# A change to a kernel

A Trainium2 kernel in Tile. Each change is traced through the code before it is run; then its result is given, and at the end why.

## The inputs

From the reference program:

~~~python
D_MODEL = 1024
BATCH = 1
SEQ = 256
DEPTH = 2
CTX_LEN = 256
GRID_W = 64
N_HEADS = 8
QK_NOPE_DIM = 128
QK_ROPE_DIM = 64
V_HEAD_DIM = 128
Q_LORA_RANK = 256
KV_LORA_RANK = 256
ROPE_BASE = 10000.0
Q_BLOCK = 128
MLA_SCALE = (QK_NOPE_DIM + QK_ROPE_DIM) ** -0.5
MLA_WIDTH = N_HEADS * V_HEAD_DIM
S5_WIDTH = 1024
S5_GROUP = 16
S5_GROUPS = S5_WIDTH // S5_GROUP
S5_STATE = 64
DT_MIN = 1e-3
DT_MAX = 1e-1
D_FF = 2816
FFN_RESIDUAL_WEIGHT = 0.5
N_ADA = 9
EPS = 1e-6
IN_SPLITS = (Q_LORA_RANK, KV_LORA_RANK, QK_ROPE_DIM, S5_WIDTH, D_MODEL)
IN_COLS = Q_LORA_RANK + KV_LORA_RANK + QK_ROPE_DIM + S5_WIDTH + 2 * D_MODEL
kernel_name = "hybrid_mla_s5_macaron_dit"
~~~

The reference program's inputs, by name, type and shape:

~~~text
x: float32 [1, 256, 1024]
c: float32 [1, 1024]
ctx: float32 [1, 256, 1024]
c_ctx: float32 [1024]
ada_w: float32 [2, 1024, 9216]
ada_b: float32 [2, 9216]
norm_pre: float32 [2, 3, 1024]
norm_post: float32 [2, 3, 1024]
ffn_w_gate: float32 [2, 2, 1024, 2816]
ffn_w_up: float32 [2, 2, 1024, 2816]
ffn_w_down: float32 [2, 2, 2816, 1024]
w_in: float32 [2, 1024, 3648]
q_norm: float32 [2, 256]
w_uq: float32 [2, 256, 1536]
kv_norm: float32 [2, 256]
w_ukv: float32 [2, 256, 2048]
w_o_mla: float32 [2, 1024, 1024]
s5_a_re: float32 [2, 2, 64, 64]
s5_a_im: float32 [2, 2, 64, 64]
s5_log_dt: float32 [2, 2, 64]
s5_b_re: float32 [2, 2, 64, 64, 16]
s5_b_im: float32 [2, 2, 64, 64, 16]
s5_c_re: float32 [2, 2, 64, 16, 64]
s5_c_im: float32 [2, 2, 64, 16, 64]
s5_d: float32 [2, 1024]
glu_w: float32 [2, 1024, 1024]
glu_b: float32 [2, 1024]
w_o_s5: float32 [2, 1024, 1024]
w_out: float32 [2, 1024, 1024]
~~~

## The kernel

This version passes the check below. Parts that the changes do not touch are left out, as marked.

~~~python
import heapq
from collections import defaultdict, deque
from contextlib import ExitStack, contextmanager
import numpy as np
import concourse.bass as bass
import concourse.tile as tile
from concourse import mybir
F32 = mybir.dt.float32
F32R = mybir.dt.float32r
I32 = mybir.dt.int32
AF = mybir.ActivationFunctionType
ALU = mybir.AluOpType
PSUM = bass.MemoryType.PSUM
DRAM = bass.MemoryType.DRAM
L = 2
D = 1024
TOK = 512
NB = 8
FF_SEGS = (5, 5, 4, 4, 4)
LEAD = 4
# ... lines 21 to 32 stand in the diff
def _ap(t, extra, dims):
    return t.strided(extra, dims)
def _f(t):
    return t.bitcast(F32)
def _ffn_plan():
    segs, b0 = [], 0
    for n in FF_SEGS:
        segs.append(list(range(b0, b0 + n)))
        b0 += n
    plan = [("gu", 0, b) for b in segs[0]]
    for i in range(1, len(segs)):
        lead = segs[i][:1] if i < len(segs) - 1 else segs[i]
        plan += [("gu", i, b) for b in lead]
        plan.append(("dn", i - 1, None))
        plan += [("gu", i, b) for b in segs[i][len(lead):]]
    plan.append(("dn", len(segs) - 1, None))
    return segs, plan
class View:
    def __init__(self, root, arr, dt):
# ... lines 52 to 57 left out
    def rearrange(self, pattern, **sizes):
        left, right = pattern.split("->")
        groups, inner = [], None
        for w in left.replace("(", " ( ").replace(")", " ) ").split():
# ... lines 62 to 66 left out
            elif inner is None:
# ... lines 68 to 71 left out
        for n, st, names in zip(self.arr.shape, self.arr.strides, groups):
            known = 1
            for w in names:
                known *= sizes.get(w, 1)
            for w in reversed(names):
                k = sizes.get(w, n // known)
# ... lines 78 to 84 left out
    def to_broadcast(self, shape):
        return View(self.root, np.broadcast_to(self.arr, shape), self.dt)
    def strided(self, extra, dims):
        arr = np.lib.stride_tricks.as_strided(
            self.root.base.reshape(-1)[self.offset() + extra:], [self.arr.shape[0]] + [n for _, n in dims],
            [self.arr.strides[0]] + [st for st, _ in dims])
# ... lines 91 to 95 left out
    def extent(self):
        p, c = divmod(self.offset(), self.root.cols)
        key = c, self.arr.shape[1:], self.arr.strides[1:]
        if key not in MASKS:
            at = np.array([c])
            for n, st in zip(*key[1:]):
                at = (at[:, None] + st * np.arange(n if st else 1)).reshape(-1)
# ... lines 103 to 116 left out
class Root:
    def __init__(self, cols, dt, tag=None, name=None, held=None):
# ... lines 119 to 122 left out
        self.uses, self.left, self.live, self.until, self.users = [], 0, held is not None, 0, []
        self.groups = []
    def held(self):
        if self.tile is None:
# ... lines 127 to 130 left out
class Scratch:
    def __init__(self, ap, key):
        self.ap, self.key = ap, key
    def __getitem__(self, idx):
        key = self.key
        for i in idx if isinstance(idx, tuple) else (idx,):
            if isinstance(i, int):
                key += (i,)
            elif i.start is not None and i.stop is not None and i.stop - i.start == 512:
# ... lines 140 to 153 left out
class Engine:
    def __init__(self, rec, name, code):
        self.rec, self.name, self.code = rec, name, code
    def __getattr__(self, method):
        return lambda *a, **kw: self.rec.record(self, method, a, kw)
class Recorder:
    CROSS, DMA_IN, DMA_OUT = 150, 650, 1000
    LATENCY = {("PE", "PE"): 0, ("PE", "DVE"): 196, ("PE", "ACT"): 197, ("PE", "POOL"): 224, ("PE", "SP"): 190,
               ("DVE", "DVE"): 127, ("DVE", "PE"): 202, ("ACT", "ACT"): 153, ("ACT", "PE"): 230}
    SPARE = {"slot": 8}
    TABLE, TILE = 1283, 90
    TABLES = {AF.Silu: 1, AF.Sigmoid: 2, AF.Exp: 3, AF.Gelu_apprx_tanh: 4}
    def __init__(self, tc):
        self.tc = tc
        nc = tc.nc
        self.tensor, self.vector = Engine(self, "tensor", "PE"), Engine(self, "vector", "DVE")
# ... lines 170 to 174 left out
    def tag(self, name, pool, cols, bufs):
        self.tags[name] = Tag(name, pool, cols, bufs)
# ... lines 177 to 180 left out
    def lasting(self, tile, shape, dt):
# ... lines 182 to 184 left out
        return View(r, r.base.reshape(shape), dt)
    @contextmanager
    def aside(self, late, pace=0.0, lazy=False):
        old = self.shift, self.side, self.pace, self.lazy
        self.shift, self.side, self.pace, self.lazy = self.shift + late, True, pace, lazy
        yield
# ... lines 191 to 193 left out
    def cost(self, eng, method, a, kw):
        out = a[0]
        n = int(np.prod(out.shape[1:])) if isinstance(out, View) else 0
        if method == "dma_start":
            return 1038 if eng == "POOL" else 525
        if eng == "PE":
            lhs, rhs = (a[1], a[2]) if method == "matmul" else (a[1], a[2])
            passes = 1 if rhs.dt != F32 else 4 if method == "matmul" else 2
            m = max(lhs.shape[-1], 32)
            if m < 128:
                return 28 + max(n, m) * passes * m / 307.2
            return 2.5 + max(n * passes / 2.4, 53.3 * min(passes, 2) * (1 if method == "transpose" else 2))
        if eng == "ACT":
            ptr = sum(isinstance(kw.get(k), View) for k in ("bias", "scale"))
            return 155 + 0.714 * n + 60 * ptr
        if eng == "POOL":
            return 150 + 2.1 * n
        if method in ("tensor_scalar", "memset", "tensor_copy"):
# ... lines 212 to 217 stand in the diff
    def record(self, engine, method, a, kw):
        op = Op()
        op.eng, op.name = engine.code, method
        op.call = engine.name, method, a, kw
        op.dur = self.cost(engine.code, method, a, kw)
        if engine.code == "DVE":
            self.shift += self.pace * op.dur
            self.spent += self.pace * op.dur
        op.key = self.now + self.shift
        op.preds, op.succs, op.roots, op.n = {}, [], [], 0
        op.bytes = 0
        if method == "dma_start":
            v = a[0] if isinstance(a[0], View) else a[1]
            op.bytes = 4 * int(np.prod(v.shape))
            d = a[1] if isinstance(a[0], View) else a[0]
            d = d.ap if isinstance(d, Scratch) else d
            if d.ap[-1][0] != 1 or d.ap[-1][1] < 128:
                op.bytes *= 2
        views = [(v, False) for v in a[1:]] + [(v, k == "accum_out") for k, v in kw.items()] + [(a[0], True)]
# ... lines 237 to 241 left out
        if engine.code == "PE":
            starts = kw.get("start", True)
            before = a[0].root.groups
            for o in before if starts else before[:1]:
                if o is not op:
# ... lines 247 to 249 left out
        if engine.code == "ACT" and method == "activation":
            op.mode = self.TABLES.get(a[2], 0)
        elif engine.code == "PE":
            op.mode = 1 if a[1].shape[-1] <= 32 else 2
        op.lazy = self.lazy
        op.main = engine.code == "PE" and not self.side
# ... lines 256 to 259 left out
    def touch(self, op, v, write):
# ... lines 261 to 263 left out
        for u in root.uses:
            o, w, q0, q1, k = u
            over = q0 < p1 and p0 < q1 and k & m
            if over and (write or w) and o is not op:
# ... lines 268 to 272 left out
        if root.tag is not None and root not in op.roots:
# ... lines 274 to 284 left out
    def schedule(self):
        ops = self.ops
        for i, op in enumerate(ops):
# ... lines 288 to 298 left out
        for op in ops:
            for r in op.roots:
                if r.users[0] is op:
# ... lines 302 to 307 left out
        engines = ["PE", "DVE", "ACT", "POOL", "SP"]
# ... lines 309 to 318 left out
        pull = dict(dict.fromkeys(engines, 0), ACT=TABLE_PULL, PE=TILE_PULL)
        order, t, left = [], 0.0, len(ops)
        self.front = 0.0
        def retry(g, i):
            op = g.parked.pop(i, None)
            if op is not None:
                heapq.heappush(ready[op.eng], (op.key, i, op))
        def wake(g):
            if g.bufs:
                for _, i in heapq.nsmallest(6, ((op.key, i) for i, op in g.parked.items())):
                    retry(g, i)
            retry(g, self.head)
        while left:
            while releases and releases[0][0] <= t:
# ... lines 333 to 339 left out
            for e in engines:
# ... lines 341 to 344 left out
                while w and w[0][0] <= t:
                    _, k, i, op = heapq.heappop(w)
                    heapq.heappush(z if op.lazy else r, (k, i, op))
                while z and z[0][0] <= self.front:
                    heapq.heappush(r, heapq.heappop(z))
                op, aside = None, []
                while r and r[0][0] <= self.front + WINDOW:
                    k, i, o = heapq.heappop(r)
                    if op is not None and k > op.key + pull[e]:
                        aside.append((k, i, o))
                        break
                    if op is not None and o.mode not in (0, mode[e]):
                        aside.append((k, i, o))
                        continue
                    if op is None and o.mode not in (0, mode[e]):
                        lack = self.lacks(o)
                        if lack is None:
                            op = o
                        else:
                            lack.tag.parked[i] = o
                        continue
                    lack = self.lacks(o)
                    if lack is None:
                        if op is not None:
                            aside.append((op.key, op.preds, op))
                        op = o
                        break
# ... lines 372 to 378 stand in the diff
                if op is None:
                    continue
                self.allot(op, retry)
                extra = 0
                if op.mode not in (0, mode[e]):
                    extra = self.TABLE if e == "ACT" else self.TILE if op.mode == 2 else 0
                    mode[e] = op.mode
                moved = True
                left -= 1
                op.start = t
                free[e] = op.end = t + op.dur + extra
                if op.bytes:
                    dma = max(dma, op.end + self.DMA_IN + 1000 * (e == "POOL")) + op.bytes / 360.0
                    op.end = dma
                if op.main:
                    self.front = max(self.front, op.key)
                order.append(op)
                op.done = True
                if op.preds == self.head:
                    while self.head < len(ops) and ops[self.head].done:
# ... lines 399 to 406 left out
                for s in op.succs:
                    lat = self.DMA_OUT if op.bytes else self.LATENCY.get((op.eng, s.eng), self.CROSS)
# ... lines 409 to 427 left out
    def lacks(self, op):
        for r in op.roots:
            if not r.live:
                g = r.tag
                same = sum(not q.live and q.tag is g for q in op.roots)
                if len(g.bufs) < same or r.lo > self.head and (
                        g.held[self.head:r.lo].max() + same > g.size
                        or op.key > self.front + SOON and len(g.bufs) < same + self.SPARE.get(g.name, 0)
                        or op.lazy and op.key > self.front and len(g.bufs) < same + LAZY_SPARE.get(g.name, 0)):
# ... lines 437 to 448 left out
    def emit(self):
        real = lambda v: v.real() if isinstance(v, View) else v.ap if isinstance(v, Scratch) else v
        for op in self.schedule():
            engine, method, a, kw = op.call
            getattr(getattr(self.tc.nc, engine), method)(*[real(v) for v in a], **{k: real(v) for k, v in kw.items()})
class Trunk:
    def __init__(self, tc, ctx, io):
        self.rec = self.nc = Recorder(tc)
        self.io = io
        pool = lambda name, **kw: ctx.enter_context(tc.tile_pool(name=name, bufs=1, **kw))
        self.cp = pool("consts")
        self.xp = pool("resid")
        self.bp = pool("blocks")
        self.pp = pool("psum", space=PSUM)
        self.dp = pool("scratch", space=DRAM)
        self.n = 0
        self.fillers = []
        r = self.rec
        r.tag("slot", self.bp, 512, SLOTS)
        r.tag("half", self.bp, 256, HALVES)
        r.tag("row", self.bp, 128, ROWS)
        r.tag("acc", self.pp, 512, 7)
        r.tag("raw", self.bp, 512, self.RAW)
        r.tag("whi", self.bp, 512, self.SPL)
        r.tag("wlo", self.bp, 512, self.SPL)
        r.tag("adr", self.bp, 128, 2)
        r.tag("tt", self.bp, 1024, 1)
# ... lines 476 to 481 stand in the diff
    def blk(self, n=512, dt=F32, name="b"):
        if name == "rs":
            return self.rec.tile("row", 128, dt, name)[:, 0:n]
        if n <= 256 and name in TEMPS:
            return self.rec.tile("half", 256, dt, name)[:, 0:n]
        return self.rec.tile("slot", 512, dt, name)[:, 0:n]
    sblk = blk
    def sm(self, n, dt=F32, tag="sm"):
        return self.rec.tile(tag, n, dt, tag)
    def acc(self):
        return self.rec.tile("acc", 512, F32, "acc")
    aux = acc
    def add_filler(self, gen, interval, delay=0.0, late=0, pace=0.0, lazy=False):
        self.fillers.append([self.rec.now + delay, interval, gen, late, pace, lazy])
    def tick(self):
        for f in list(self.fillers):
            while f[0] <= self.rec.now:
                self.rec.spent = 0.0
                with self.rec.aside(f[0] - self.rec.now + f[3], *f[4:]):
                    d = next(f[2], 0)
# ... lines 502 to 504 left out
                f[0] += (f[1] if d is None else d) + self.rec.spent
    def drain(self, gen=None):
        for f in list(self.fillers):
            if gen is None or f[2] is gen:
                with self.rec.aside(0):
                    for _ in f[2]:
# ... lines 511 to 513 left out
    def set_stream(self, items):
        self.chunks = [(src[:, c:min(c + 512, n)], min(512, n - c), side)
                       for src, n, side in items for c in range(0, n, 512)]
        self.count = [-(-n // 512) for _, n, _ in items]
# ... lines 518 to 540 left out
    def gemm(self, out, w, rhs, u0=0):
        for k, r in enumerate(rhs):
            self.mm3(out, w, u0 + k, r, k == 0, k == len(rhs) - 1)
    def split(self, src, n=512, hi=None, lo=None, scale=None):
        hi = self.blk(n, F32R, "hi") if hi is None else hi
        lo = self.blk(n, F32R, "lo") if lo is None else lo
# ... lines 547 to 561 left out
    def rsqrt(self, v):
        nc = self.nc
        n = v.shape[-1]
        y, w, z = (self.blk(n, name="rs") for _ in range(3))
# ... lines 566 to 575 left out
    def rstd(self, r, width, n=1):
        v = self.blk(64 * n, name="rs")
        self.nc.vector.tensor_scalar(v, self.region(r, n), 1.0 / width, EPS, op0=ALU.mult, op1=ALU.add)
        return self.rsqrt(v)
    def spread(self, p, y):
        p = self.aux()[:, 0:256] if p is None else p
        for j in range(4):
            self.nc.tensor.matmul(p[:, 64 * j:64 * j + 64], self.ident[:, 32 * j:32 * j + 1].to_broadcast([128, 128]),
                                  y, start=True, stop=True)
        return p
    def squares(self, src):
        q = self.blk(256, name="sq")
        self.nc.scalar.activation(self.flat(q) if len(src.shape) == 3 else q, src, AF.Square)
        return q
    def close(self, l, s, i, h, po, fast, last=False):
# ... lines 591 to 596 left out
        xy = self.blk(256, name="sq")
        e = self.nc.vector if fast else self.nc.gpsimd
        e.tensor_tensor(self.flat(xy), self.part(self.x[i][:], h), po, op=ALU.mult)
        self.stat(3 * h + 1, G2[:, c:c + 1].to_broadcast([128, 32]), q)
        self.stat(3 * h + 2, G[:, c:c + 1].to_broadcast([128, 32]), xy)
    ADA_AHEAD = 4
    def ada_gen(self, units):
        nc = self.nc
        halves = [(l, m, h) for l, m in units for h in range(2)]
        halves[1:3] = halves[2], halves[1]
        pieces = [(*x, kt) for x in halves for kt in range(8)]
        tiles = {}
        nxt = 0
        def load(upto):
            nonlocal nxt
            while nxt < min(upto, len(pieces)):
                l, m, h, kt = pieces[nxt]
                w = self.rec.tile("slot", 512, F32, "aw")
                c = m * 1024 + h * 512
                nc.sync.dma_start(w, self.io["ada_w"][l, kt * 128:(kt + 1) * 128, c:c + 512])
                tiles[nxt] = w
                nxt += 1
        tail = []
        def finish(l, m, h, row):
            tp = self.aux()[:, 0:128]
            nc.tensor.transpose(tp, row, self.ident)
            c = m * 8 + h * 4
            nc.vector.tensor_tensor(_ap(self.mods[l], c * 2, [[2, 4], [1, 2]]), _ap(tp, 0, [[32, 4], [1, 2]]),
                                    _ap(self.adab, l * 72 + c, [[1, 4], [0, 2]]), op=ALU.add)
            if h == 1:
                self.have[l, m] = True
        for i, (l, m, h, kt) in enumerate(pieces):
            load(i + 1)
            if kt == 2 and tail:
                finish(*tail.pop())
            c = 0
            w = tiles.pop(i)
            for j in range(4):
                nc.tensor.matmul(self.misc[32 * j:32 * j + 32, c:c + 128], self.silu[:, kt, :],
                                 w[:, j * 128:(j + 1) * 128], start=False, stop=False, skip_group_check=True)
            if kt == 7:
                row = self.sm(128, tag="adr")
                nc.scalar.activation(row, self.misc[:, c:c + 128], AF.Copy)
                nc.scalar.activation(self.misc[:, c:c + 128], self.zeros, AF.Copy)
                tail.append((l, m, h, row))
# ... lines 642 to 653 stand in the diff
        o = A.rearrange("p (b r) -> p b r", r=2)
        for b in (slice(0, 4), slice(4, 8)):
            nc.vector.tensor_scalar(o[:, b], v[:, b], 1.0, None, op0=ALU.add)
            nc.vector.tensor_tensor(o[:, b], o[:, b], g[:, b], op=ALU.mult)
# ... lines 658 to 665 stand in the diff
        o = G.rearrange("p (b r) -> p b r", r=2)
        nc.vector.tensor_tensor(o, v, g, op=ALU.mult)
        if weight != 1.0:
            nc.vector.tensor_scalar(G, G, weight, None, op0=ALU.mult)
        G2 = self.const([128, 16], name="cG2")
        nc.vector.tensor_tensor(G2, G, G, op=ALU.mult)
        self.gcoef[l, s] = G, G2
    def lead(self, nrm, evac):
        for h in (1,) if nrm.xonly else (0, 1):
            for j in range(LEAD // 2):
                ws = [self.wget(), self.wget()]
                bank = self.acc()
                for k in range(NB):
                    if j == 0:
                        with self.rec.ahead(URGENT):
                            nrm.block(h, k)
                    rhs = tuple(self.part(t, h) for t in nrm.h[k])
                    for i in range(2):
# ... lines 684 to 686 left out
    def fill_ada(self, n):
        for _ in range(n):
            if next(self.ada, 0) == 0:
                return
    def gated(self, sg, pg, pu, out):
        nc = self.nc
        nc.scalar.activation(sg, pg, AF.Silu)
# ... lines 694 to 696 left out
    def ffn(self, l, f, xonly, nrm, nxt):
# ... lines 698 to 704 left out
        def evac(h, j, bank):
            if j not in g:
                g[j] = self.blk(n, F32R, "hi"), self.blk(n, F32R, "lo")
            sg = self.flat(self.blk(256, name="sg"))
# ... lines 709 to 711 left out
        for kind, si, b in plan[LEAD // 2:]:
            if kind == "gu":
# ... lines 714 to 717 left out
                g[b] = self.blk(n, F32R, "hi"), self.blk(n, F32R, "lo")
                self.gated(self.blk(n, name="sg"), pg, pu_, g[b])
# ... lines 720 to 725 left out
            for ob in range(NB):
# ... lines 727 to 732 left out
                if si == 0:
                    y[ob] = self.blk(n, name="y")
# ... lines 735 to 740 left out
        for h in ((1,) if xonly else (0, 1)):
            u = 0
            for ob in range(NB):
# ... lines 744 to 752 left out
                self.close(l, s, ob, h, yv, ob > 5, out.pre is None)
# ... lines 754 to 757 left out
    def mixer(self, l, last, nrm, nxt):
# ... lines 759 to 770 left out
        self.add_filler(s5, 2200.0)
# ... lines 772 to 776 left out
        def evac(hf, j, bank):
            for i in range(2):
                b = 2 * j + i
                if hf == 0:
                    ut[b] = self.blk(name="u")
# ... lines 782 to 788 left out
        for b in range(LEAD, NB):
# ... lines 790 to 792 left out
            ut[b] = self.blk(name="u")
# ... lines 794 to 796 left out
        def lora(rhs, nn, gcol, r0):
            raw = []
            for b in range(2):
# ... lines 800 to 802 left out
                r = self.blk(nn, name="lr")
# ... lines 804 to 826 left out
        kr = self.blk(name="kr")
# ... lines 828 to 833 left out
        for j in range(2):
            for b in range(NB):
# ... lines 836 to 838 left out
                sg = self.blk(n, name="sg")
# ... lines 840 to 843 left out
        def reload(j, b):
            t = self.blk(n, name="sgr")
# ... lines 846 to 850 left out
        def load_y(b):
            yv, uv = self.blk(n, name="ys"), self.blk(n, name="ur")
# ... lines 853 to 883 left out
        for b in range(NB):
# ... lines 885 to 887 left out
            sg = self.blk(n, name="sg")
            nc.scalar.activation(sg, p[:, 0:n], AF.Sigmoid, bias=self.gb[:, l * 8 + b:l * 8 + b + 1], scale=1.0)
# ... lines 890 to 907 left out
        y = [self.blk(n, name="y") for _ in range(NB)]
# ... lines 909 to 934 left out
    def rope(self, t):
# ... lines 936 to 938 left out
        r = self.blk(256, name="rp")
# ... lines 940 to 942 left out
    def attention(self, l, xo, cq, ckv, krh, krl):
# ... lines 944 to 947 left out
        def project_q(g):
# ... lines 949 to 956 left out
            r = self.blk(n, name="qr")
            nc.scalar.activation(r, p, AF.Copy)
            self.rope(r[:, x0:x0 + 256])
            st = [self.blk(n, F32R, "qs") for _ in range(2)]
# ... lines 961 to 997 left out
        def softmax(p, nk):
            mx, ss = self.sm(1, tag="mx"), self.sm(1, tag="ss")
            nc.vector.tensor_reduce(mx, p, axis=mybir.AxisListType.X, op=ALU.max)
            nc.vector.tensor_scalar(mx, mx, -SCALE, None, op0=ALU.mult)
            e = self.blk(nk, name="pr")
            nc.scalar.activation(e, p, AF.Exp, bias=mx, scale=SCALE, accum_out=ss)
# ... lines 1004 to 1007 left out
        def scores(qs, kv, j):
            out = {}
            for half in parts:
                nk = 512 if half else 256
                for t in range(2):
                    p = self.acc()[:, 0:nk]
                    c0 = (x0 if half else 0) + t * 128
                    score(p, qs, kv, j, slice(c0, c0 + 128), nk)
                    out[half, t] = softmax(p, nk)
            return out
        def apply(hd, kv, j, pr):
            vv = kv[1]
            oh_, ol_ = self.blk(n, F32R, "ohi"), self.blk(n, F32R, "olo")
            o[hd] = (oh_, ol_)
            for half in parts:
                npair = 2 if half else 1
                pt = []
                for kp in range(npair):
                    p = self.acc()
                    for i in range(2):
                        for t in range(2):
                            c = (kp * 2 + i) * 128
                            nc.tensor.transpose(p[:, i * 256 + t * 128:i * 256 + (t + 1) * 128],
                                                pr[half, t][:, c:c + 128], self.ident)
# ... lines 1032 to 1044 left out
                else:
                    oh, ol = self.part(oh_, half), self.part(ol_, half)
# ... lines 1047 to 1071 left out
    def s5_tables(self, l):
        nc = self.nc
        v = nc.vector
        W = 192
        prm, prm2 = self.sblk(2 * W, name="prm"), self.sblk(W, name="prm")
        nc.sync.dma_start(prm, self.io["s5p"][l, :, 0:2 * W])
        nc.sync.dma_start(prm2, self.io["s5p"][l, :, 2 * W:3 * W])
        are, aim, ldt = prm[:, 0:W], prm[:, W:2 * W], prm2
        tt = [self.sblk(512, name="ta") for _ in range(8)]
        T = [t[:, i * W:(i + 1) * W] for t in tt for i in range(2)][:15]
        x, th, kf, r, q, tw, em, ex, u, u2, s, c, sh, omc, sn = T
# ... lines 1083 to 1085 left out
        yield
# ... lines 1087 to 1099 left out
        yield
# ... lines 1101 to 1114 left out
        yield
# ... lines 1116 to 1120 left out
        cs, nr, ni, f1, f2, inv = kf, r, q, u, u2, s
        v.tensor_scalar(cs, omc, -1.0, 1.0, op0=ALU.mult, op1=ALU.add)
        v.tensor_tensor(nr, em, cs, op=ALU.mult)
# ... lines 1124 to 1129 left out
        yield
# ... lines 1131 to 1139 left out
        v.tensor_tensor(abr, ex, cs, op=ALU.mult)
        abi = ni
        yield
# ... lines 1143 to 1148 left out
        pc, ps = [cs[:, A]], [sn[:, A]]
        for i in range(8):
            w = self.sm(64, tag="phw")
# ... lines 1152 to 1156 left out
        yield
        def ladder(cols):
# ... lines 1159 to 1163 left out
            for m, (a, b) in zip((1, 2, 4), cols):
                bb = [t.unsqueeze(2).to_broadcast([128, 64, m]) for t in (a, b)]
# ... lines 1166 to 1170 left out
        yield
        E["hi"] = ladder([(pc[6 + i], ps[6 + i]) for i in range(3)])
        yield
        X = {}
        tmp = [self.sblk(512, name="xt") for _ in range(2)]
        V = lambda t: t.rearrange("p (c j) -> p c j", j=8)
        def powers(re, im, cr, ci, i0):
# ... lines 1178 to 1183 left out
            for m in (1, 2, 4):
                k = min(m, 8 - i0 - m)
                bb = [t[:, :, i0 + m - 1:i0 + m].to_broadcast([128, 64, k]) for t in (Rv, Iv)]
# ... lines 1187 to 1189 left out
        for d in range(2):
# ... lines 1191 to 1196 left out
            yield
        re, im = self.sblk(512, name="fr"), self.sblk(512, name="fi")
        powers(re, im, abr[:, A], abi[:, A], 1)
        yield
        fo = (self.sblk(512, name="fo"), self.sblk(512, name="fo"))
        fb = [t[:, A].unsqueeze(2).to_broadcast([128, 64, 8]) for t in (f1, f2)]
# ... lines 1203 to 1208 left out
        yield
    def s5_build(self, l):
        nc = self.nc
        v = nc.vector.tensor_tensor
        if self.s5t is None:
            yield from self.s5_tables(l)
# ... lines 1215 to 1229 left out
        def load(b):
            t = [self.sblk(k, name="pa") for k in (512, 512, 256)]
            for i, k in enumerate((512, 512, 256)):
                nc.sync.dma_start(t[i], self.io["s5b"][l, b, :, i * 512:i * 512 + k])
# ... lines 1234 to 1236 left out
        for b in range(NB):
            ec, es, w1, w2 = (self.sblk(512, name="e") for _ in range(4))
            hi = [_ap(t, 64 * b, [[8, 8], [1, 8], [0, 8]]) for t in E["hi"]]
            lo = [_ap(t, 64 * b, [[8, 8], [0, 8], [1, 8]]) for t in E["lo"]]
            for o, (x1, y1, x2, y2), op, w in ((ec, (hi[0], lo[0], hi[1], lo[1]), ALU.subtract, w1),
# ... lines 1242 to 1246 left out
                yield
            for i, t in enumerate((ec, es)):
                later(1, lambda i=i, t=t, b=b: nc.gpsimd.dma_start(
                    self.stg[l][b][:, 4096 + 512 * i:4608 + 512 * i], t))
        for b in range(NB):
# ... lines 1252 to 1255 left out
            for d in range(2):
                gs = [t[:, d * 64 + 8 * b:d * 64 + 8 * b + 8].unsqueeze(2).to_broadcast([128, 8, 16]) for t in (g1, g2)]
# ... lines 1258 to 1267 left out
            yield
# ... lines 1269 to 1271 left out
            def kernels(PT, half, stg=stg, kp=kp, c0=c0):
                for j in (2 * half, 2 * half + 1):
                    def mm(col, n, ops):
                        for i, (d, gi, rhs) in enumerate(ops):
# ... lines 1276 to 1282 left out
                for d in range(2):
                    o = 2048 + d * 1024 + half * 512
# ... lines 1285 to 1289 left out
            for half in range(2):
                PT = {}
                for d in range(2):
                    P, W = self.sblk(512, name="P"), self.sblk(512, name="PW")
                    g0 = 8 * b + 4 * half
                    cs = [_ap(t, d * 128 + 64 * half, [[16, 4], [0, 8], [1, 16]]) for t in (pa[:, 256:512], pc)]
# ... lines 1296 to 1300 left out
                    v(pv, xs[0], cs[0], op=ALU.mult)
                    v(wv, xs[1], cs[1], op=ALU.mult)
                    v(P, P, W, op=ALU.add)
                    PT[d] = P
                    if d == 1:
                        later(3, lambda PT=PT, half=half, f=kernels: f(PT, half))
                    step()
                    yield
            later(5, kout)
            V = lambda t: t.rearrange("p (a s c) -> p a s c", a=4, s=8)
            for d in range(2):
# ... lines 1312 to 1316 left out
                for ri, (x1, y1, x2, y2, op) in enumerate(((fr, br, fi, bi, ALU.subtract), (fr, bi, fi, br, ALU.add))):
# ... lines 1318 to 1330 left out
                    yield
        while queue:
            step()
            yield
    def s5_run(self, l, xo):
# ... lines 1336 to 1342 left out
        def load_m(b):
            t = [self.sblk(512, name="m1l") for _ in range(6)]
# ... lines 1345 to 1348 left out
        def load_p(b):
            t = [self.sblk(512, name="pl") for _ in range(4)]
# ... lines 1351 to 1362 left out
        def readout_x(b, X, uc, pf, tt):
            py = self.aux()
            for gi in range(8):
                a, g2 = gi // 2, gi % 2
                half, gg = gi // 4, gi % 4
                q = slice(32 * gg, 32 * gg + 32)
                ops = ((pf[half], gg * 128, X[g2][:, a * 128 + k0:a * 128 + 64]),
                       (pf[2 + half], gg * 128, X[g2][:, a * 128 + 64:a * 128 + 96]),
                       (tt, gi * 128, uc[:, gi * 64 + k0:gi * 64 + 64]))
                for i, (w, c, xs) in enumerate(ops):
                    nc.tensor.matmul(py[q, half * 128:half * 128 + 128], xs, w[:, c:c + 128], start=(i == 0),
                                     stop=(i == 2))
            yt = self.blk(256, name="yt")
# ... lines 1376 to 1379 left out
        def readout(b, X, uc, pf, tt):
# ... lines 1381 to 1383 left out
            for gi in range(8):
                a, g2 = gi // 2, gi % 2
                half, gg = gi // 4, gi % 4
                ops = ((pf[half], gg * 128, X[g2][:, a * 128 + k0:a * 128 + 64]),
                       (pf[2 + half], gg * 128, rev(X[g2], a * 128 + 64)),
                       (tt, gi * 128, uc[:, gi * 64 + k0:gi * 64 + 64]))
                for i, (w, c, rhs) in enumerate(ops):
# ... lines 1391 to 1400 left out
        while self.u_ready < 1:
            yield
        u_next = load_u(0)
        yield 14000.0
        prev = None
        for b in range(NB + 1):
            if prev is not None:
                store(prev[0], readout(*prev))
                prev = None
                yield
# ... lines 1411 to 1415 left out
            pss = [self.acc() for _ in range(2)]
# ... lines 1417 to 1427 left out
            yield
            pv = [ps.rearrange("p (c r j) -> p c r j", r=2, j=64) for ps in pss]
            def rotate(o, e, ri):
                for i, ps in enumerate(pv):
                    v(V(o)[:, 4 * i:4 * i + 4], V(e)[:, 4 * i:4 * i + 4], ps[:, :, ri, :], op=ALU.mult)
            t1, t2, t3, t4 = (self.sblk(512, name="t") for _ in range(4))
# ... lines 1434 to 1436 left out
            yield
# ... lines 1438 to 1444 left out
            yield
            nc.vector.memset(V(R)[:, :, 0:1], 0.0)
            w1, w2 = (self.sblk(512, name="w") for _ in range(2))
            nc.vector.tensor_tensor_scan(w1, R, t1, 0.0, op0=ALU.mult, op1=ALU.add)
            nc.vector.tensor_tensor_scan(w2, R, t3, 0.0, op0=ALU.mult, op1=ALU.add)
            yield
            if b + 1 < NB:
                while self.u_ready <= b + 1:
                    yield
                u_next = load_u(b + 1)
            X = [self.sblk(512, name="X") for _ in range(2)]
# ... lines 1456 to 1459 left out
            for o, x1, x2 in ((t1, w1, ec), (t2, w2, es), (t3, w1, es), (t4, w2, ec)):
                v(V(o)[:, :, at], V(x1)[:, :, at], V(x2)[:, :, at], op=ALU.mult)
                if o is t3:
                    yield
            pair = lambda t: t.rearrange("p (a d j) -> p a d j", d=2, j=64)
            for ri, (a_, b_, op) in enumerate(((t1, t2, ALU.subtract), (t3, t4, ALU.add))):
# ... lines 1466 to 1473 left out
                if ri == 0:
                    yield
            yield
            yield
            prev = (b, X, uc, pf, tt)
    def stream(self):
        io = self.io
        items = []
        add = lambda src, n, side=False: items.append((src, n, side))
        for l in range(L):
            def ffn(f):
                gu, dn = io["w_gu"], io["w_dn"]
                segs, plan = _ffn_plan()
                halves = 1 if l == L - 1 and f == 1 else 2
# ... lines 1488 to 1501 left out
            for h in range(2):
                for b in range(LEAD):
                    add(io["w_in"][l, b], 1024, h == 1)
            for b in range(LEAD, 29):
                add(io["w_in"][l, b], 1024)
            for g in range(4):
                add(io["w_q"][l, g], 768)
                add(io["w_kv"][l, g], 1024)
            for m in range(4):
                for b in range(8):
                    add(io["w_sq"][l, m, b], 1024)
            for b in range(4, 8) if l < L - 1 else ():
                add(io["w_sq"][l, 3, b], 1024, True)
            ffn(1)
        return items
    def run(self):
        nc, io = self.nc, self.io
        ld = lambda shape, src, name: self._ld(shape, src, name)
        cvec = ld([128, 8, 2], io["cvec"], "cvec")
        self.silu = self.const([128, 8, 32])
        nc.vector.memset(self.silu, 0.0)
        nc.scalar.activation(self.silu[:, :, 0:2], cvec, AF.Silu)
        self.misc = self.rec.lasting(self.pp.tile([128, 512], F32, name="misc", tag="misc", bufs=1), [128, 512], F32)
        nc.vector.memset(self.misc, 0.0)
        self.ones = self.const([128, 32])
        nc.vector.memset(self.ones, 1.0)
        self.zeros = self.const([128, 128])
        nc.vector.memset(self.zeros, 0.0)
        self.ve = [self.const([128, 64], name="ve") for _ in range(2)]
        self.mods = [self.const([128, 144]) for _ in range(L)]
# ... lines 1532 to 1538 stand in the diff
        nc.gpsimd.dma_start(self.adab, io["ada_b"])
        self.fill_ada(1)
        self.npre = ld([128, 48], io["npre"], "npre")
        self.x = [self.rec.lasting(self.xp.tile([128, 512], F32, name=f"x{i}"), [128, 512], F32) for i in range(NB)]
        self.sgn = ld([128, 1], io["sgn"], "sgn")
        dr = lambda shape, nm: [Scratch(self.dp.tile(shape, F32, name=f"{nm}{l}")[:], (nm, l)) for l in range(L)]
        self.u_dram = dr([NB, 8, 128, 64], "ud")
        self.y_dram = dr([NB, 8, 128, 64], "yd")
        self.sig_dram = dr([2, NB, 128, 512], "sd")
        self.k_dram = dr([NB, 128, 240], "kd")
        self.stg = dr([NB, 128, 5120], "stg")
        self.set_stream(self.stream())
        nc.vector.memset(self.s5c["bz"], 0.0)
        bld = self.s5_build(0)
        for i in range(NB):
            nc.sync.dma_start(self.x[i], io["x"][i])
            self.fill_ada(1)
        nrm = Norm(self, None, (0, 0), None, False)
        for i in range(NB):
            for h in range(2):
                self.stat(3 * h, self.ones, self.squares(self.part(self.x[i][:], h)))
        for h in range(2):
            nc.vector.tensor_scalar(self.ve[h], self.region(3 * h), D * EPS, None, op0=ALU.add)
            nc.vector.memset(self.region(3 * h), 0.0)
            nrm.chain(h)
        self.fill_ada(8)
        self.make_coef(0, 0)
        self.rot = ld([128, 128], io["rot"], "rot")
        self.cos = ld([128, 256], io["cos"], "cos")
        self.sin = ld([128, 256], io["sin"], "sin")
        self.npost = ld([128, 48], io["npost"], "npost")
        self.qn = ld([128, 4], io["qn"], "qn")
        self.kvn = ld([128, 4], io["kvn"], "kvn")
# ... lines 1572 to 1577 stand in the diff
                self.add_filler(bld, 0.0, 1000.0, LATE_B, PACE_A)
            def to_mixer(y):
                self.drain(bld)
                self.s5t = None
                self.make_coef(l, 1)
                return Norm(self, (l, 0), (l, 1), y, False)
            def to_ffn2(y):
                self.make_coef(l, 2)
                return Norm(self, (l, 1), (l, 2), y, xo)
            def to_next(y):
                if xo:
                    return Norm(self, (l, 2), None, y, True, io["out"])
                self.make_coef(l + 1, 0)
                return Norm(self, (l, 2), (l + 1, 0), y, False)
            nrm = self.ffn(l, 0, False, nrm, to_mixer)
            nrm = self.mixer(l, xo, nrm, to_ffn2)
            if not xo:
                bld = self.s5_build(l + 1)
                self.add_filler(bld, 0.0, 1000.0, LATE_C, PACE_B)
# ... lines 1597 to 1599 left out
    def _ld(self, shape, src, name):
        t = self.const(shape, name=name)
        self.nc.sync.dma_start(t, src)
        return t
class Norm:
    def __init__(self, T, post, pre, y, xonly, out=None):
        self.T, self.post, self.pre, self.y, self.xonly, self.out = T, post, pre, y, xonly, out
        self.h = [None] * NB
        self.bc = {}
    def chain(self, h):
        T, v = self.T, self.T.nc.vector
        bank = T.acc()
        b1, b2 = bank[:, 0:256], bank[:, 256:512]
        self.bc[h] = T.flat(b1), T.flat(b2)
        if self.post is not None:
            r = T.rstd(3 * h, D)
            T.spread(b1, r)
            if self.pre is not None:
                a = T.blk(64, name="rs")
                v.tensor_tensor(a, r, T.region(3 * h + 1), op=ALU.mult)
                v.scalar_tensor_tensor(a, T.region(3 * h + 2), 2.0, a, op0=ALU.mult, op1=ALU.add)
                v.tensor_tensor(a, a, r, op=ALU.mult)
                v.tensor_tensor(T.ve[h], T.ve[h], a, op=ALU.add)
            v.memset(T.region(3 * h, 3), 0.0)
        if self.pre is not None:
            w = T.blk(64, name="rs")
            v.tensor_scalar(w, T.ve[h], D * EPS, 1.0 / D, op0=ALU.max, op1=ALU.mult)
            T.spread(b2, T.rsqrt(w))
    def block(self, h, i):
        T, nc = self.T, self.T.nc
        b1, b2 = self.bc[h]
        xv = T.part(T.x[i][:], h)
        c = i * 2 + h
        if self.post is not None:
            G = T.gcoef[self.post][0]
            t = T.flat(T.blk(256, name="po"))
            nc.vector.scalar_tensor_tensor(t, T.part(self.y[i], h), G[:, c:c + 1], b1, op0=ALU.mult, op1=ALU.mult)
            (nc.vector if i < 2 else nc.gpsimd).tensor_tensor(xv, xv, t, op=ALU.add)
        if self.out is not None:
            nc.sync.dma_start(self.out[i].rearrange("p (s k) -> p s k", s=8), xv)
        if self.pre is None:
            return
        A, B = T.coef[self.pre]
        if self.h[i] is None:
            n = 256 if self.xonly else 512
            self.h[i] = T.blk(n, F32R, "hhi"), T.blk(n, F32R, "hlo")
        hi, lo = (T.part(t, h) for t in self.h[i])
        t, w = (T.flat(T.blk(256, name="pn")) for _ in range(2))
        nc.vector.tensor_tensor(t, xv, b2, op=ALU.mult)
        nc.scalar.activation(hi, t, AF.Identity, bias=B[:, c:c + 1], scale=A[:, c:c + 1])
        nc.scalar.activation(w, t, AF.Identity, bias=B[:, c:c + 1], scale=A[:, c:c + 1])
        nc.vector.tensor_tensor(lo, w, _f(hi), op=ALU.subtract)
def build(tc, io):
    with ExitStack() as ctx:
        t = Trunk(tc, ctx, io)
# ... lines 1655 to 1657 left out
def _cols(v):
    v = np.asarray(v)
    return np.ascontiguousarray(np.moveaxis(v.reshape(-1, 128), 0, 1))
def _tok(a):
    return np.asarray(a).reshape(32, 8, 8, 128).transpose(2, 3, 1, 0)
def _chan(a, axis):
    a = np.asarray(a)
    s = a.shape
    a = a.reshape(s[:axis] + (8, 8, 16) + s[axis + 1:])
    return np.swapaxes(a, axis + 1, axis + 2).reshape(s)
def _blocks(w):
    k, m = w.shape
    return np.asarray(w).reshape(k // 128, 128, m // 128, 128).transpose(2, 1, 0, 3).reshape(m // 128, 128, k)
def layout(i):
    a = {k: np.asarray(v) for k, v in i.items()}
    o = {}
    c = np.ascontiguousarray
    xs = np.stack([_tok(a["ctx"][0]), _tok(a["x"][0])], axis=3)
# ... lines 1676 to 1681 stand in the diff
    o["w_gu"] = gu.reshape(L, 2, 2, 8, 128, 22, 128).transpose(0, 1, 5, 2, 4, 3, 6).reshape(L, 2, 22, 2, 128, 1024)
    dn = a["ffn_w_down"].reshape(L, 2, 22, 128, 8, 128)
    parts, k0 = [], 0
    for seg in FF_SEGS:
        p = dn[:, :, k0:k0 + seg].transpose(0, 1, 4, 2, 3, 5).reshape(L, 2, seg, 8, 128, 128)
        parts.append(p.transpose(0, 1, 2, 4, 3, 5).reshape(L, 2, seg, 128, 1024))
        k0 += seg
    o["w_dn"] = np.concatenate(parts, axis=2)
    wi, wq, wkv, sq = [], [], [], []
    for l in range(L):
        w = a["w_in"][l]
        cq, ckv, kr, u, gm, gs = np.split(w, np.cumsum([256, 256, 64, 1024, 1024]).tolist(), axis=1)
        wi.append(_blocks(np.concatenate([_chan(u, 1), cq, ckv, kr, kr, gm, gs], axis=1)))
        q = a["w_uq"][l].reshape(2, 128, 4, 2, 192)
        nope = q[..., 0:128].transpose(2, 1, 3, 0, 4).reshape(4, 128, 512)
        rope = q[..., 128:192].transpose(2, 1, 0, 3, 4).reshape(4, 128, 256)
        wq.append(np.concatenate([nope, rope], axis=2))
        kv = a["w_ukv"][l].reshape(2, 128, 4, 2, 256)
        kn = kv[..., 0:128].transpose(2, 1, 3, 0, 4).reshape(4, 128, 512)
        vv = kv[..., 128:256].transpose(2, 1, 0, 3, 4).reshape(4, 128, 512)
        wkv.append(np.concatenate([kn, vv], axis=2))
        sq.append(np.stack([_blocks(a["w_o_mla"][l]), _blocks(_chan(_chan(a["glu_w"][l], 0), 1)),
                            _blocks(_chan(a["w_o_s5"][l], 0)), _blocks(a["w_out"][l])]))
    o["w_in"], o["w_q"], o["w_kv"], o["w_sq"] = (np.stack(t) for t in (wi, wq, wkv, sq))
# ... lines 1706 to 1708 left out
    p = np.stack([a["s5_a_re"], a["s5_a_im"], ldt], axis=1)
    pa = p.reshape(L, 3, 2, 32, 2, 64).transpose(0, 4, 5, 1, 3, 2).reshape(L, 128, 3, 64)
    pb = p.transpose(0, 4, 1, 2, 3).reshape(L, 64, 3, 128)
    o["s5p"] = np.concatenate([pa, np.concatenate([pb, pb], axis=1)], axis=3).reshape(L, 128, 576)
    b = np.stack([a["s5_b_re"], a["s5_b_im"]], axis=1)
    cc = np.stack([a["s5_c_re"], a["s5_c_im"]], axis=1)
    ba = b.reshape(L, 2, 2, 8, 4, 2, 64, 16).transpose(0, 3, 5, 6, 1, 2, 4, 7).reshape(L, 8, 128, 256)
    bs = b.reshape(L, 2, 2, 8, 8, 64, 16).transpose(0, 3, 1, 5, 2, 4, 6)
    cs = cc.reshape(L, 2, 2, 8, 8, 16, 64).transpose(0, 3, 1, 6, 2, 4, 5)
    st = lambda t: (t.reshape(L, 8, 128, 256), t[:, :, ::-1].reshape(L, 8, 128, 256))
    b1, b2 = st(bs)
    c1, c2 = st(cs)
# ... lines 1721 to 1730 left out
    tok = (8 * np.arange(32)[None, :] + np.arange(8)[:, None]).reshape(-1)
    inv = np.float32(10000.0) ** (-np.arange(16, dtype=np.float32) / np.float32(16))
    ar = (tok // 64).astype(np.float32)[None, :] * inv[:, None]
    ac = (tok % 64).astype(np.float32)[None, :] * inv[:, None]
    ang = np.concatenate([ar, ar, ac, ac] * 2, axis=0)
# ... lines 1736 to 1738 left out
def kernel(**inputs):
# ... lines 1740 to 1742 left out
    arrays, io = {}, {}
    for k, v in layout(inputs).items():
        arrays[f"in_{k}_dram"] = v
        io[k] = nc.dram_tensor(f"in_{k}_dram", v.shape, mybir.dt.from_np(v.dtype), kind="ExternalInput").ap()
    io["out"] = nc.dram_tensor("out_0_dram", (8, 128, 256), F32, kind="ExternalOutput").ap()
    with tile.TileContext(nc) as tc:
        build(tc, io)
    r = run_bass_kernel_spmd(nc, [arrays], core_ids=[0])
    y = np.asarray(r.results[0]["out_0_dram"]).reshape(8, 128, 8, 32)
    return np.ascontiguousarray(y.transpose(3, 2, 0, 1).reshape(1, 256, 1024))
~~~

## The check

Each version is built for the chip and then run in the instruction-level simulator with its race detector on. The run must end, and the outputs must be finite and agree with the reference within bounds. A version can fail by a data race, a semaphore race, a deadlock, NaN or inf, wrong values, a read of memory that it has not written, or a refusal by the build. The simulator fills memory that was never written with NaN and refuses most reads of bytes that still belong to an earlier tile. Tile gives a tile its slot at its first write; tiles of one tag take their slots in the order in which the code first writes them, while other ready work may be reordered; a deadlock over slots is found when the kernel is built.

## Change 1, to the kernel above

~~~diff
--- before.py
+++ after.py
@@ -21,12 +21,14 @@
 LATE_A, LATE_B, LATE_C, URGENT = 0, 10000, 10000, 1500
 PACE_A, PACE_B = 1.4, 2.8
 WINDOW, SOON, TABLE_PULL, TILE_PULL = 20000, 3000, 4000, 8000
-SLOTS, HALVES, ROWS = 65, 12, 10
+SLOTS, HALVES, ROWS = 61, 12, 10
 W_AHEAD = 10000
 TEMPS = ("sq", "bc", "pn", "po", "rs", "sg", "rp", "adr", "yt")
 SCALE = float((128 + 64) ** -0.5)
 EPS = 1e-6
 MAGIC = 12582912.0
+ADA_ROWS = [(0, 5), (0, 6), (0, 7), (0, 8), (1, 0), (1, 1), (1, 2), (1, 3), (1, 4), (1, 5), (1, 6), (1, 7), (1, 8)]
+ROWS_FROM, ROWS_PACE = 300000.0, 4.0
 ADA_PACE = 7500.0
 LAZY_GAP, LAZY_DMA = 150, 2000
 LAZY_SPARE = {"slot": 6}
@@ -212,6 +214,8 @@
             return 67 + 0.52 * n
         if method == "tensor_reduce":
             return 67 + 1.04 * int(np.prod(a[1].shape[1:]))
+        if method == "tensor_tensor_reduce":
+            return 200 + 1.042 * n
         if method == "reciprocal":
             return 70 + 6.2 * n
         return 67 + 1.042 * n + (62 if method == "scalar_tensor_tensor" and isinstance(a[2], View) else 0)
@@ -372,7 +376,7 @@
                     lack.tag.parked[i] = o
                 for x in aside:
                     heapq.heappush(r, x)
-                if op is None and z and not (e == "PE" and w and w[0][0] < t + LAZY_GAP
+                if op is None and z and not (e in ("PE", "DVE") and w and w[0][0] < t + LAZY_GAP
                                              or z[0][2].bytes and dma > t + LAZY_DMA):
                     if self.lacks(z[0][2]) is None:
                         op = heapq.heappop(z)[2]
@@ -476,6 +480,7 @@
         r.tag("phw", self.bp, 64, 2)
         for t in ("mx", "ss"):
             r.tag(t, self.bp, 1, 6)
+        r.tag("ah", self.bp, 1, 4)
     def const(self, shape, dt=F32, name="c"):
         self.n += 1
         return self.rec.lasting(self.cp.tile(shape, dt, name=f"{name}{self.n}"), shape, dt)
@@ -642,12 +647,41 @@
             yield
         finish(*tail.pop())
         yield
+    def ada_rows(self, units):
+        nc = self.nc
+        cs = {}
+        for r in (1, 0):
+            cs[r] = [self.const([128, 512], name="crow") for _ in range(2)]
+            for i in range(2):
+                nc.sync.dma_start(cs[r][i], self.io["crow"][r, i].to_broadcast([128, 512]))
+                nc.scalar.activation(cs[r][i], cs[r][i], AF.Silu)
+        for u, (l, m) in enumerate(units):
+            both = l < L - 1 or m < 5
+            for b in range(8):
+                w = [self.blk(name="ar") for _ in range(2)]
+                for i in range(2):
+                    nc.sync.dma_start(w[i], self.io["ada_t"][u, b, :, i * 512:i * 512 + 512])
+                for r in (0, 1) if both else (1,):
+                    c = m * 16 + b * 2 + r
+                    to = self.mods[l][:, c:c + 1]
+                    half = self.sm(1, tag="ah")
+                    for i in range(2):
+                        o = self.blk(name="aj") if r == 0 else w[i]
+                        nc.vector.tensor_tensor_reduce(
+                            o, w[i], cs[r][i], op0=ALU.mult, op1=ALU.add, scale=1.0,
+                            scalar=half if i else self.adab[:, l * 72 + m * 8 + b:l * 72 + m * 8 + b + 1],
+                            accum_out=to if i else half)
+                yield
+            self.have[l, m] = True
+    def need(self, l, m):
+        while not self.have.get((l, m)):
+            next(self.adv if (l, m) in ADA_ROWS else self.ada)
     def modv(self, l, m):
         return self.mods[l][:, m * 16:(m + 1) * 16]
     def make_coef(self, l, s):
         nc = self.nc
-        while not all(self.have.get((l, m)) for m in (3 * s, 3 * s + 1)):
-            next(self.ada)
+        for m in (3 * s, 3 * s + 1):
+            self.need(l, m)
         A = self.const([128, 16], name="cA")
         g = self.npre[:, (l * 3 + s) * 8:(l * 3 + s) * 8 + 8].unsqueeze(2).to_broadcast([128, 8, 2])
         v = self.modv(l, 3 * s + 1).rearrange("p (b r) -> p b r", r=2)
@@ -658,8 +692,7 @@
         self.coef[l, s] = (A, self.modv(l, 3 * s))
     def make_gcoef(self, l, s, weight):
         nc = self.nc
-        while not self.have.get((l, 3 * s + 2)):
-            next(self.ada)
+        self.need(l, 3 * s + 2)
         G = self.const([128, 16], name="cG")
         g = self.npost[:, (l * 3 + s) * 8:(l * 3 + s) * 8 + 8].unsqueeze(2).to_broadcast([128, 8, 2])
         v = self.modv(l, 3 * s + 2).rearrange("p (b r) -> p b r", r=2)
@@ -1532,7 +1565,8 @@
         self.have, self.coef, self.gcoef = {}, {}, {}
         self.s5t = self.gate = None
         self.s5c = dict(r8=self.const([128, 64]), g1=self.const([128, 128]), g2=self.const([128, 128]), bz=self.const([128, 512]))
-        self.ada = self.ada_gen([(l, m) for l in range(L) for m in range(9)])
+        self.ada = self.ada_gen([(l, m) for l in range(L) for m in range(9) if (l, m) not in ADA_ROWS])
+        self.adv = self.ada_rows(ADA_ROWS)
         self.adab = self.const([128, 144], name="adab")
         self.ident = self.const([128, 128], name="ident")
         nc.gpsimd.dma_start(self.ident, io["ident"])
@@ -1572,6 +1606,7 @@
         self.sd = ld([128, 16], io["sd"], "sd")
         self.gb = ld([128, 16], io["gb"], "gb")
         self.add_filler(self.ada, ADA_PACE, 2000.0, LATE_A, 0.0, True)
+        self.add_filler(self.adv, 0.0, ROWS_FROM, LATE_A, ROWS_PACE, True)
         for l in range(L):
             xo = l == L - 1
             if l == 0:
@@ -1676,6 +1711,8 @@
     o["x"] = xs.reshape(8, 128, 512)
     o["cvec"] = np.stack([a["c_ctx"].reshape(8, 128), a["c"][0].reshape(8, 128)], axis=-1).transpose(1, 0, 2)
     o["ada_w"] = a["ada_w"]
+    o["ada_t"] = np.stack([a["ada_w"][l][:, m * 1024:m * 1024 + 1024].T.reshape(8, 128, 1024) for l, m in ADA_ROWS])
+    o["crow"] = np.stack([a["c_ctx"].reshape(2, 1, 512), a["c"][0].reshape(2, 1, 512)])
     o["ada_b"] = _cols(a["ada_b"])
     o["npre"], o["npost"] = _cols(a["norm_pre"]), _cols(a["norm_post"])
     gu = np.stack([a["ffn_w_gate"], a["ffn_w_up"]], axis=2)
~~~

### Trace

1. Hunks in order.
 - SLOTS goes from 65 to 61 (tag "slot", 512 fp32 each). ADA_ROWS, ROWS_FROM and ROWS_PACE are new.
 - A cost is added for `tensor_tensor_reduce`.
 - The lazy gate in `schedule` now covers DVE as well as PE.
 - Tag "ah" is new: width 1, 4 buffers.
 - `ada_rows` is new. It uses four const tiles "crow", slot tiles "ar" and "aj", "ah" tiles, and writes into `self.mods`. `need` is new.
 - `make_coef` and `make_gcoef` call `need`.
 - `self.ada` loses 13 units, `self.adv` is created, and a filler is added for it.
 - `layout` gains `ada_t` and `crow`.

2. Space. Four slots fewer frees 4 × 2048 = 8192 bytes per partition. Four "crow" tiles add 4 × 2048 = 8192, and four "ah" tiles add a little. The pool sizes HALVES, ROWS, RAW, SPL and many consts cannot all be formed from the printed lines, so the total is not known. Net growth is only the "ah" tag, well under a KiB.

3. Input layout. `crow` stacks two (2, 1, 512) arrays to (2, 2, 1, 512), so `crow[r, i]` is [1, 512] and broadcasts to 128 partitions. A DMA source may repeat. `cvec` also puts c_ctx at r = 0 and c at r = 1, so the r index agrees. `ada_t` holds `ada_w[l][:, m*1024:...].T.reshape(8, 128, 1024)`: block b, partition p is output column b·128+p, and the free axis is the input index. With i = 0 the slice is 0:512 and with i = 1 it is 512:1024, matching `reshape(2, 1, 512)`. There are 13 units, and `u` enumerates the same list.

4. Columns. `c = m * 16 + b * 2 + r`. The old `finish` writes at `c * 2` with c = m·8+h·4 and steps [[2, 4], [1, 2]], which is m·16 + (4h+j)·2 + r. These agree. Bias is `adab[:, l*72 + m*8 + b]`, the same as in `finish`.

5. The reduction chain. First trip, u = 0, (l, m) = (0, 5), b = 0, r = 0: i = 0 seeds with the bias and writes `half`; i = 1 seeds with `half` and writes `to`. For r = 0 the product goes to "aj"; for r = 1 it overwrites `w[i]` in place after the r = 0 use. Is the accumulator write tracked? `(v, k == "accum_out") for k, v in kw.items()` marks it a write, and `scalar` enters as a read. The same-engine read of `half` is the hazard that the Trainium skill's VectorE page says needs a semaphore; Tile generates semaphores from tracked accesses. All operands are fp32 in SBUF starting at partition 0, so the quadrant rule does not bite. No page gives the exact builder rules of this instruction.

6. Slots. Per `b` step there are two "ar", up to two "aj" at once, and "ah" with 4 buffers. Each "ah" is written at i = 0 and last read at i = 1, before the next one is written. No cycle appears in the printed lines. The last lines of `lacks` are left out.

7. `need`. Can it run off the end of `self.adv`? The last unit is (1, 8). At b = 7 the generator yields and only afterwards sets `self.have[l, m] = True`, then ends. If `need(1, 8)` makes that final `next`, StopIteration escapes. If the filler already advanced it, `next(f[2], 0)` absorbs the end. The filler starts about 300000 after its addition. Its pace of 4 × about 734 per op gives about 11.7 µs per full step and 5.9 µs per half step, hence roughly 1.0 ms in all, likely done before the last FFN's gate is asked for. This remains possible, not certain.

8. Which columns of `mods` are written? `both = l < L - 1 or m < 5`, with L = 2. Middle trip, (1, 4): 4 < 5, so r runs over (0, 1) and 16 columns are written. Trip (1, 5): l = 1 is not below 1 and 5 is not below 5, so `for r in ... (1,)` writes only odd columns: 81, 83, ..., 95. Columns 80, 82, ..., 94 are skipped. Last trip, (1, 8): even columns 128 to 142 are skipped. In all, 4 × 8 = 32 columns of `mods[1]` are skipped.

9. Does anything else write them? `self.ada` is filtered by `if (l, m) not in ADA_ROWS`, so `finish` never reaches (1, 5) to (1, 8). `self.mods = [self.const([128, 144]) for _ in range(L)]` is followed directly by `self.have, self.coef, ...`, with no memset. `const` only wraps `lasting` around a new tile; two lines of `lasting` are left out, but its last line just forms a View. In the version before, `finish` wrote both r values with `[[2, 4], [1, 2]]`, so the gap is new.

10. Does anything read them? `modv` returns all 16 columns. `make_gcoef(1, 1)` takes `v = self.modv(l, 5)` rearranged as "(b r)" and runs `nc.vector.tensor_tensor(o, v, g, op=ALU.mult)` over all of it, including r = 0. Those eight columns hold the NaN fill. `make_coef(1, 2)` does the same: `tensor_scalar(o[:, b], v[:, b], 1.0, ...)` covers both r of m = 7. `make_gcoef(1, 2)` reads m = 8.

11. Does NaN reach the output? In layer 1 after the mixer, `xonly` makes h = 1 only: `c = i * 2 + h` is odd and picks good columns. `Norm.lead` also uses `(1,)`. So the final values may well stay finite. The fault is the read itself: VectorE takes never-written bytes as input on every schedule, because no writer exists.

12. The DVE lazy gate and the cost change alter only the order in which tracked operations are issued. Nothing there undoes the missing write.

13. Weighing. The read of 32 never-written columns of `mods[1]` is certain on every schedule and is first met at `make_gcoef(1, 1)`. The escaping StopIteration in `need` is possible only if the filler lags. The remaining doubt is that the NaN stays in unused columns and may go unnoticed. The forecast is a failure by reading unwritten memory.

Verdict before the run: it reads memory that it has not written, or goes out of bounds (chance of passing: 33 in 100).

### Result

The version read memory that it had not written, or went out of bounds.

~~~text
RuntimeError: Attempt to read data for sbuf tensor c8_77 (id: 13) accessed memory that's partially uninitialized
~~~

## Trying a fix

Steps 8 to 10 found this fault. The number in c8_77 from `const` fits `self.mods[1]`: cvec 1, silu 2, ones 3, zeros 4, `ve` 5 and 6, `mods` 7 and 8. "Partially uninitialized" fits its 32 skipped even columns.

~~~diff
--- before.py
+++ after.py
@@ -1563,4 +1563,5 @@
         self.ve = [self.const([128, 64], name="ve") for _ in range(2)]
         self.mods = [self.const([128, 144]) for _ in range(L)]
+        nc.vector.memset(self.mods[1], 0.0)
         self.have, self.coef, self.gcoef = {}, {}, {}
         self.s5t = self.gate = None
~~~

The memset precedes every writer in program order and covers all 144 columns, so the full-width reads for m = 5 to 8 find zeros in the unused context columns. It takes no space. The build had finished, so slots and the `StopIteration` of step 7 did not bite, though the schedule may move slightly. Wrong values or a race later in the run, hidden by the early stop, remain the main risk. Chance of passing: 85 in 100.

The patched version passed the check.

The run confirms that one writer for `mods[1]` ends the refusal; no chip ran it. The patch gives the unwritten bytes a value, which quiets the check; as far as the printed lines show, it changes no used value and gives up nothing of the change. The forecast's "full-width reads for m = 5 to 8" is false: the printed ones are m = 5, 7 and 8. In `need`, the `StopIteration` of step 7 could be mended by setting `have` before the last `yield`.

## Why change 1 failed

The checker's rule, taken from the message, is here that a VectorE instruction may not read a tile while part of what it reads has no writer. The old kernel was protected by `finish`, whose `[1, 2]` step wrote both r. The first such reader is likely `make_gcoef(1, 1)`, half of whose columns 80 to 95 were written; the message names no instruction.

The memset initialises the bytes but does not compute the missing modulations. That suffices if nobody uses them: the printed `lead`, `ffn` and `block` take h = 1 there, with `c = i * 2 + h` odd. Without the memset a chip would in that case compute unused columns from whatever bytes were there, so probably only the checker objects; the column index in `close` is left out, and no chip was run.

The trace in hindsight. Steps 8 to 10 decided it, and they hold on the columns, the writers and the reader `make_gcoef(1, 1)`.

Step 9 is false in "two lines of `lasting` are left out": the marker "lines 182 to 184 left out" covers three, so the absence of a fill there rested partly on unseen lines; the message settles it. Step 11 is false in "`Norm.lead`": `lead` is a method of `Trunk`.

Step 7's escaping StopIteration stands unchanged in the patched version and was not met in its run. Its recount holds: 72 full steps of about 11.7 µs and 32 half steps of 5.9 µs give about 1.0 ms by the cost model. Step 13 is false in "The read of 32 never-written columns": the printed full-width readers take 24 of them, those of (1, 5), (1, 7) and (1, 8). `make_coef` only hands `modv(1, 6)` on as `B`, which `block` reads one column at a time. Step 13's doubt, that unused NaN might go unnoticed, is settled: the read itself is refused. Steps 2 and 6 left the space total and `lacks` open, partly on left-out lines; the patched version's pass shows that the slots and the space suffice.

To carry over. When a change computes only the columns that are later used, check every VectorE reader that still takes the whole tile: each column it reads needs a writer, even if its result is discarded.
